# A change to a kernel

A Trainium2 kernel in Tile. Each change is traced through the code before it is run; then its result is given, and at the end why.

## The inputs

From the reference program:

~~~python
D_MODEL = 1024
BATCH = 1
SEQ = 512
DEPTH = 2
N_MIXERS = 3
HEAD_DIM = 64
EPS = 1e-6
NEG_INF = -1e30
A_HEADS = D_MODEL // HEAD_DIM
A_WINDOWS = (128, 512, 2048)
A_DILATIONS = (1, 4, 16)
A_GROUPS = len(A_WINDOWS)
ROPE_THETA = 500000.0
ROPE_DIMS = HEAD_DIM // 4
B_CONV_WIDTH = 3
C_Q_HEADS = D_MODEL // HEAD_DIM
C_KV_HEADS = 4
C_THETA = 10000.0
Q_BLOCK = 128
GRID_W = 64
D_FF = 4 * D_MODEL
N_A = len(range(0, DEPTH, N_MIXERS))
N_B = len(range(1, DEPTH, N_MIXERS))
N_C = len(range(2, DEPTH, N_MIXERS))
kernel_name = "hybrid_dilated_conv_axial_gqa_encoder"
_drawn_inputs = setup_inputs
def setup_inputs(seed: int = 0) -> dict:
    key = jax.random.key(seed)
    ks = jax.random.split(key, 20)
    D, Dh = D_MODEL, HEAD_DIM
    nrm = lambda k, shape, fan_in: jax.random.normal(k, shape, jnp.float32) * (fan_in ** -0.5)
    gain = lambda k, shape: 1.0 + 0.02 * jax.random.normal(k, shape, jnp.float32)
    c_cols = (C_Q_HEADS + 2 * C_KV_HEADS) * Dh
    return {
        "x": jax.random.normal(ks[0], (BATCH, SEQ, D), jnp.float32),
        "norm1": gain(ks[1], (DEPTH, D)),
        "norm2": gain(ks[2], (DEPTH, D)),
        "a_wqkv": nrm(ks[3], (N_A, D, A_GROUPS * 3 * D), D),
        "a_q_gain": gain(ks[4], (N_A, A_GROUPS, Dh)),
        "a_k_gain": gain(ks[5], (N_A, A_GROUPS, Dh)),
        "a_wo": nrm(ks[6], (N_A, D, D), D),
        "b_win": nrm(ks[7], (N_B, D, 3 * D), D),
        "b_conv": nrm(ks[8], (N_B, B_CONV_WIDTH, D), B_CONV_WIDTH),
        "b_wout": nrm(ks[9], (N_B, D, D), D),
        "c_wqkv": nrm(ks[10], (N_C, D, c_cols), D),
        "c_q_gain": gain(ks[11], (N_C, Dh)),
        "c_k_gain": gain(ks[12], (N_C, Dh)),
        "c_wo": nrm(ks[13], (N_C, D, D), D),
        "mlp_w1": nrm(ks[14], (DEPTH, D, D_FF), D),
        "mlp_w2": nrm(ks[15], (DEPTH, D_FF, D), D_FF),
    }
def setup_inputs(seed=0):
    import zlib
    import numpy as np
    out = dict(_drawn_inputs(seed))
    spreads = {}
    factors = {'norm1': 2.676, 'a_q_gain': 8.0, 'a_k_gain': 8.0, 'norm2': 3.435}
    for name, (base, spread) in spreads.items():
        noise = np.random.default_rng([zlib.crc32(name.encode()), seed]).standard_normal(out[name].shape)
        drawn = base * np.exp(spread * noise) if base else spread * noise
        out[name] = __import__('jax').numpy.asarray(drawn.astype(out[name].dtype))
    for name, factor in factors.items():
        out[name] = (out[name] * factor).astype(out[name].dtype)
    return out
~~~

## The kernel

This version passes the check below. Parts that the changes do not touch are left out, as marked.

~~~python
import heapq
from contextlib import ExitStack
import numpy as np
import concourse.bass as bass
import concourse.tile as tile
from concourse import mybir
from concourse._compat import with_exitstack
from concourse.masks import make_identity
F32 = mybir.dt.float32
R32 = mybir.dt.float32r
I32 = mybir.dt.int32
AF = mybir.ActivationFunctionType
ALU = mybir.AluOpType
AX = mybir.AxisListType
PSUM = bass.MemoryType.PSUM
DRAM = bass.MemoryType.DRAM
S = 512
D = 1024
FF = 4096
KT = D // 128
EPS = 1e-6
NEG = -1e30
NPAIR = 8
_C2M = (np.arange(128) + 112) % 128
_KEYC = (32 * np.arange(4)[:, None] + 16 + 16 * (np.arange(128) // 64) + np.arange(128) % 16) % 128
_KEYR = np.arange(128) // 16 % 4
def _constants():
# ... lines 28 to 35 left out
    p = np.arange(128)
    for n, b in enumerate((0, 1, 3)):
        tq = 4 * _C2M[32 * b + p % 32] + p // 32
        tk = np.concatenate([4 * _C2M[_KEYC[j]] + _KEYR for j in ((b - 1, b) if b else (0, 3))])
        m0[:, n] = np.where(np.abs(tq[:, None] - tk[None, :]) <= 64, 0.0, NEG)
    m12 = np.zeros((128, 2, 128), np.float32)
    dm = _C2M[:, None] - _C2M[None, :]
    m12[:, 0] = np.where(np.abs(dm) <= 64, 0.0, NEG)
    m12[:, 1] = np.where(dm % 4 == 0, 0.0, NEG)
    return {"rope": rope.reshape(128, 4, 32), "m0": m0, "m12": m12.reshape(128, 256)}
_P = dict(sqA=0.2, rsA=0.8, mulA=1.8, dmA=0.3, TA=5.2, dT=0.4, sqB=0.2, rsB=0.65, mulB=1.2, dmB=0.2, TB=3.4, S0=0.4, dS=1.0,
          S12=4.4, dS12=0.6, E=(6.6, 8.2), dE=0.2, dN=0.08, P=(9.8, 12.6), dP=0.6, lP=1.2, qA=0, qB=0, pA=2, pB=2, pN=0, vA=0, vB=0)
PLACES = [
    _P, _P, _P, _P,
    dict(sqA=0.1, rsA=0.8, mulA=1.2, dmA=0.3, TA=3.2, dT=0.3, sqB=0.2, rsB=0.65, mulB=1.2, dmB=0.2, TB=2.8, S0=1.6,
         dS=0.56, S12=3.7, dS12=0.37, E=(5.0, 5.38), dE=0.02, dN=0.04, P=(7.0, 8.54), dP=0.4, lP=0.69, qA=0, qB=0, pA=2,
         pB=1, pN=6, vA=0, vB=0),
]
@with_exitstack
def trunk_kernel(ctx, tc, x, norm1, norm2, wqkv, qgain, kgain, wo, win, conv, wout, w1, w2, c_rope, c_m0, c_m12, out):
    nc = tc.nc
    pe, act, dve, pool, sync = nc.tensor, nc.scalar, nc.vector, nc.gpsimd, nc.sync
    ctx.enter_context(tc.manual_schedule())
    def ptile(p, shape, dt, name, **kw):
        return p.tile(shape, dt, name=name, **kw)
    def f32(ap):
        return ap.bitcast(F32)
    blocks, loads = [], []
    tasks = []
    count, clock, now = [0], [0.0], [0.0]
    def at(pos, fn):
        count[0] += 1
        heapq.heappush(tasks, (pos, count[0], fn))
    def after(d, fn):
        at(now[0] + d, fn)
    const = ctx.enter_context(tc.tile_pool(name="const", bufs=1))
    wp = ctx.enter_context(tc.tile_pool(name="wp", bufs=1))
    dram = ctx.enter_context(tc.tile_pool(name="dram", bufs=1, space=DRAM))
    stacks = {}
    def open_pool(key, side="left", **kw):
        es = stacks.setdefault(key, ExitStack())
        return es.enter_context(tc.tile_pool(name=f"{key}{len(stacks)}", side=side, reuse_waits="tile", **kw))
    def close_pool(key):
        stacks.pop(key).close()
    def add_unit(cols, load, stat_mov, nb, alloc, width, done, begin=None, kblocks=((0, 1), (2, 3), (4, 5), (6, 7))):
        unit = {}
        ks = [k for b in kblocks for k in b]
        for i, blk in enumerate(kblocks):
            def emit(ws, blk=blk):
                if blk[0] == ks[0]:
                    if begin:
                        begin()
                    unit["ps"] = [alloc(n) for n in range(nb)]
                ops = []
                for n in range(nb):
                    for kt, (wh, wl) in zip(blk, ws):
                        prs = stat_mov(kt, wh, wl, n)
                        for q, (a, b) in enumerate(prs):
                            def mm(n=n, a=a, b=b, st=(kt == ks[0] and q == 0), sp=(kt == ks[-1] and q == len(prs) - 1)):
                                pe.matmul(unit["ps"][n][:, :width], a, b, start=st, stop=sp)
                                if sp:
                                    done(n, unit["ps"][n])
                            ops.append(mm)
                return ops
            size = len(blk) * nb * width / 2048.0
            blocks.append(dict(first=len(loads), n=len(blk), emit=emit, start=clock[0], size=size))
            clock[0] += size
            for kt in blk:
                loads.append((cols, lambda raw, kt=kt: load(raw, kt)))
    ident = ptile(const, [128, 128], F32, "ident")
    cols = ptile(const, [128, 64], F32, "cols")
    ones = ptile(const, [128, 128], R32, "ones")
    small = ptile(const, [128, 24], F32, "small")
    rcol, epsq, ss0 = (small[:, 4 * i:4 * i + 4] for i in range(3))
    G1, G2, CW, QG, KG = 0, 16, 32, 56, 59
    def rsqrt(y, v, ti, t):
# ... lines 112 to 114 left out
        for _ in range(3):
            dve.tensor_mul(t, y, y)
            dve.scalar_tensor_tensor(t, t, -0.5, v, op0=ALU.mult, op1=ALU.mult)
            dve.scalar_tensor_tensor(y, t, 1.5, y, op0=ALU.add, op1=ALU.mult)
    oTp = open_pool("oT", side="right", bufs=1)
    oT = [ptile(oTp, [128, S], F32, f"oT{p}") for p in range(NPAIR)]
    hgp = open_pool("hgA", side="right", bufs=1)
    hgA = [(ptile(hgp, [128, S], R32, f"hgh{k}"), ptile(hgp, [128, S], R32, f"hgl{k}")) for k in range(KT)]
    ab = open_pool("attn", bufs=1)
    tabA = ptile(ab, [128, 2, 4, 4, 2, 16], F32, "tabA")
    tabB = ptile(ab, [128, 2, 4, 2, 2, 16], F32, "tabB")
    msk0 = ptile(ab, [128, 3, 256], F32, "msk0")
    msk12 = ptile(ab, [128, 256], F32, "msk12")
    rawA = [ptile(ab, [128, 4, 128], F32, f"rawA{r}") for r in range(4)]
    rawB = [ptile(ab, [128, 2, 128], F32, f"rawB{r}") for r in range(4)]
    stA = ptile(ab, [128, 5, 32], F32, "stA")
    stB = ptile(ab, [128, 5, 16], F32, "stB")
    qk = {}
    for nm, w in (("q0", 512), ("k0", 512), ("q1", 512), ("q2", 512), ("k1", 1024), ("k2", 1024)):
        qk[nm] = (ptile(ab, [128, w], R32, nm + "h"), ptile(ab, [128, w], R32, nm + "l"))
    v0 = ptile(ab, [128, 4, 4, 128], R32, "v0")
    sm0 = ptile(ab, [128, 2, 4, 256], F32, "sm0")
    sm12 = ptile(ab, [128, 2, 4, 256], F32, "sm12")
    mxs = ptile(ab, [128, 2, 8, 8], F32, "mxs")
    psG = open_pool("psG", side="right", space=PSUM, bufs=4)
    psT = open_pool("psT", space=PSUM, bufs=3)
    psO = open_pool("psO", space=PSUM, bufs=1)
    xs = dram.tile([KT, 128, S], F32, name="xs")
    v0d = [dram.tile([4, 144, 512], F32, name=f"v0d{i}") for i in range(NPAIR // 2)]
    xr = x[0].rearrange("(m r) d -> m r d", r=4)
    outr = out[0].rearrange("(m r) d -> m r d", r=4)
    wq5 = wqkv[0].rearrange("k (g w n) -> k g w n", g=3, w=3)
    xt = sm0.rearrange("p a b c -> p (a b) c").rearrange("p (h r) c -> p h r c", h=2)
    def xblk(r, kt):
        return xtile[kt // 4][:, r, 128 * (kt % 4):128 * (kt % 4) + 128]
    xtile = [sm0.rearrange("p h b c -> p (h b c)").rearrange("p (r c) -> p r c", r=4),
             sm12.rearrange("p h b c -> p (h b c)").rearrange("p (r c) -> p r c", r=4)]
    def load_x(lo, hi):
        dst = xtile[lo // 512][:, :, lo % 512:lo % 512 + hi - lo]
        sync.dma_start(dst[16:128], xr[0:112, :, lo:hi])
        sync.dma_start(dst[0:16], xr[112:128, :, lo:hi])
    def setup():
        vec = ptile(ab, [16, 128], F32, "vec", tag="tmpO")
        act.dma_start(vec, norm1.rearrange("l (k c) -> (l k) c", c=128))
        load_x(0, 128)
        load_to(1)
# ... lines 161 to 167 left out
        make_identity(nc, ident)
        act.activation(small[:, 12:13], ident[:, 0:1], AF.Exp)
        warm = ptile(psT, [128, 512], F32, "st")
        for i in range(12):
            pe.transpose(warm[:, 128 * (i % 4):128 * (i % 4) + 128], ident, ident)
        pv = ptile(psT, [128, 512], F32, "st")
        pe.transpose(pv[:, :16], vec, ident[:16, :16])
        dve.tensor_copy(cols[:, :16], pv[:, :16])
    def setup2():
        box["v"] = vec = ptile(ab, [64, 128], F32, "vec2", tag="tmpO")
        sync.dma_start(vec[0:16], norm2.rearrange("l (k c) -> (l k) c", c=128))
        sync.dma_start(vec[16:40], conv[0].rearrange("w (k c) -> (w k) c", c=128))
        for h in range(2):
            sync.dma_start(vec[40:43, 64 * h:64 * h + 64], qgain[0])
            sync.dma_start(vec[43:46, 64 * h:64 * h + 64], kgain[0])
        box["gb"] = gb = ptile(ab, [128, 2, 3, 16], F32, "gb", tag="tmpR1", bufs=2)
        box["rope"] = ptile(ab, [128, 4, 32], F32, "rope", tag="tmpR2", bufs=2)
        sync.dma_start(gb[:, 0], qgain[0, :, 0:16].partition_broadcast(128))
        sync.dma_start(gb[:, 1], kgain[0, :, 0:16].partition_broadcast(128))
        sync.dma_start(box["rope"], c_rope)
        sync.dma_start(msk0, c_m0)
        sync.dma_start(msk12, c_m12)
    def tables(ty):
        gb, rope = box["gb"], box["rope"]
        dst, w = (tabA, ty) if ty < 4 else (tabB, ty - 4)
        g = gb[:, ty % 2, ty // 2]
        for h in range(2):
            for a in range(2):
                s = slice(8 * a, 8 * a + 8)
                o = slice(8 * (1 - a), 8 * (1 - a) + 8)
                dve.tensor_mul(dst[:, 0, :, w, h, s], rope[:, :, s], g[:, None, s].to_broadcast([128, 4, 8]))
                dve.tensor_mul(dst[:, 1, :, w, h, s], rope[:, :, 16 + 8 * a:24 + 8 * a],
                               g[:, None, o].to_broadcast([128, 4, 8]))
    def gain_cols():
        pv = ptile(psT, [128, 512], F32, "st")
        pe.transpose(pv[:, :46], box["v"][:46, :], ident[:46, :46])
        dve.tensor_copy(cols[:, 16:62], pv[:, :46])
        for b in (0, 64):
            dve.memset(cols[b:b + 16, QG:QG + 6], 1.0)
        dve.tensor_scalar_mul(cols[:, QG:QG + 3], cols[:, QG:QG + 3], 0.125)
    def zeros(nm, i):
        v = f32(qk[nm][i]).rearrange("p (r h c) -> p r h c", r=4, h=2)
        dve.memset(v[0:64, :, 1], 0.0)
        dve.memset(v[64:128, :, 0], 0.0)
    box = {}
    def x_squares(r, hf):
        sq = ptile(ab, [128, 512], F32, f"sqx{r}{hf}", tag="sq", bufs=2)
        act.activation(sq, xtile[hf][:, r], AF.Square, accum_out=mxs[:, hf, 0, r:r + 1])
    def x_stats():
        dve.tensor_add(ss0, mxs[:, 0, 0, 0:4], mxs[:, 1, 0, 0:4])
        v, ti, t = (mxs[:, 0, 1 + i, 0:4] for i in range(3))
        dve.tensor_scalar(out=v, in0=ss0, scalar1=1.0 / D, scalar2=EPS, op0=ALU.mult, op1=ALU.add)
        dve.tensor_scalar_mul(epsq, v, EPS)
        rsqrt(rcol, v, ti, t)
    def split(hi, lo, src, scale=None, eng=None):
        if scale is None:
            act.copy(hi, src)
            (eng or dve).tensor_sub(lo, src, f32(hi))
        else:
            act.activation(hi, src, AF.Copy, scale=scale)
            dve.scalar_tensor_tensor(lo, src, scale, f32(hi), op0=ALU.mult, op1=ALU.subtract)
    def xT_fill(kt):
        ps = ptile(psT, [128, 512], F32, "st")
        for r in range(4):
            pe.transpose(ps[:, 128 * r:128 * r + 128], xblk(r, kt), ident)
        hi, lo = hgA[kt]
        g = cols[:, G1 + kt:G1 + kt + 1]
        st = ptile(ab, [128, S], F32, f"xst{kt}", tag=f"pt{kt % 3}l")
        act.activation(hi, ps, AF.Copy, scale=g)
        act.copy(st, ps)
        dve.scalar_tensor_tensor(lo, st, g, f32(hi), op0=ALU.mult, op1=ALU.subtract)
        sync.dma_start(xs[kt], st)
    st = [dict() for _ in range(NPAIR)]
    def place(p):
        return PLACES[min(p, 1 + (p + 1) % 2) if p < 6 else p - 3]
    def evacA(p):
        def f(r, ps):
            need("TA", p - 1, 4)
            (dve.tensor_copy if place(p)["vA"] >> r & 1 else act.copy)(rawA[r].rearrange("p a b -> p (a b)"), ps)
            mark("evA", p)
        return f
    def evacQ2(p):
        def f(r, ps):
            need("TB", p - 1, 2)
            (dve.tensor_copy if place(p)["vB"] >> r & 1 else act.copy)(rawB[r].rearrange("p a b -> p (a b)"), ps[:, 0:256])
            mark("evB", p)
        return f
    def evacV(p, c0):
        def f(r, ps):
            if r == 0:
                st[p]["v"] = ptile(vp, [128, 4, 2, 128], R32, "vh"), ptile(vp, [128, 4, 2, 128], R32, "vl")
            split(*(t[:, r].rearrange("p a b -> p (a b)") for t in st[p]["v"]), ps[:, c0:c0 + 256], rcol[:, r:r + 1])
            mark("evV", p)
        return f
    def evacB(p):
        def f(r, ps):
            evacQ2(p)(r, ps)
            evacV(p, 256)(r, ps)
        return f
    def evacC(m):
        def f(r, ps):
            t = ptile(ab, [128, 4, 2, 64], R32, f"v0s{r}", tag="tmpV", bufs=2)
            split(t[:, :, 0], t[:, :, 1], ps[:, 0:256].rearrange("p (h d) -> p h d", h=4), rcol[:, r:r + 1])
            t = f32(t).rearrange("p h s d -> p (h s d)")
            sync.dma_start(v0d[m][r, 0:128], t)
            sync.dma_start(v0d[m][r, 128:144], t[0:16])
            if r == 3:
                after(0.5, load_v0)
        def load_v0():
            need("PV", 2 * m - 1, 8)
            mark("v0", m)
            for a in range(2):
                for r in range(4):
                    sync.dma_start(f32(v0)[64 * a + 16 * r:64 * a + 16 * r + 16].rearrange("p j h c -> p j (h c)"),
                                   v0d[m][r, 16 + 16 * a:144].rearrange("(j c) n -> c j n", c=16)[:, 0:8 - a:2])
        return f
    def norm_sq(raw, stt, ng, r, on_pool):
        n = 64 * ng
        sq = ptile(ab, [128, 512], F32, "sqq", tag="sq", bufs=2)
        v = raw[r].rearrange("p a b -> p (a b)")
        if on_pool:
            pool.tensor_mul(sq[:, :n], v, v)
        else:
            act.activation(sq[:, :n], v, AF.Square)
        dve.tensor_reduce(stt[:, 0, ng * r:ng * r + ng], sq[:, :n].rearrange("p (a b) -> p a b", b=64), op=ALU.add, axis=AX.X)
    def norm_rs(stt, ng):
        dve.scalar_tensor_tensor(stt[:, 1].rearrange("p (r a) -> p r a", r=4), stt[:, 0].rearrange("p (r a) -> p r a", r=4),
                                 1.0 / 64, epsq[:, :, None].to_broadcast([128, 4, ng]), op0=ALU.mult, op1=ALU.add)
        rsqrt(stt[:, 2], stt[:, 1], stt[:, 3], stt[:, 4])
    def norm_mul(raw, stt, ng, tab, r, eng):
        v = raw[r].rearrange("p a (h d) -> p (a h) d", d=64)
        dve.tensor_mul(v, v, stt[:, 2, ng * r:ng * r + ng, None].to_broadcast([128, ng, 64]))
        rot = v[:, :, 0:16]
        t1 = ptile(ab, [128, 8, 16], F32, "tmpR1", bufs=2)
        t2 = ptile(ab, [128, 8, 16], F32, "tmpR2", bufs=2)
        tb = tab.rearrange("p s r w h d -> p s r (w h) d")
        eng.tensor_mul(t1[:, :ng], rot, tb[:, 0, r])
        eng.tensor_mul(t2[:, :ng, 0:8], v[:, :, 8:16], tb[:, 1, r, :, 0:8])
        eng.tensor_mul(t2[:, :ng, 8:16], v[:, :, 0:8], tb[:, 1, r, :, 8:16])
        eng.tensor_add(rot, t1[:, :ng], t2[:, :ng])
    def qk_fill(raw, w, nm, ty):
        ps = ptile(psT, [128, 512], F32, "st")
        for r in range(4):
            o = ps[:, 128 * r:128 * r + 128]
            if nm[1] == "0":
                n = 32 if nm[0] == "q" else 16
                o = ps.rearrange("p (b r c) -> p r b c", r=4, c=n)[:, r]
            pe.transpose(o, raw[r][:, w, :], ident)
        hi, lo = qk[nm]
        g = cols[:, QG + ty // 2 + 3 * (ty % 2):QG + ty // 2 + 3 * (ty % 2) + 1]
        if nm[0] == "q":
            split(hi, lo, ps, g)
        elif nm == "k0":
            for d0, s0, n in ((0, 64, 448), (448, 0, 64)):
                split(hi[:, d0:d0 + n], lo[:, d0:d0 + n], ps[:, s0:s0 + n], g)
        else:
            for h in range(2):
                pp = slice(64 * h, 64 * h + 64)
                pv = ps[pp].rearrange("p (r c) -> p r c", r=4)
                hv, lv = (t[pp].rearrange("p (r h c) -> p r h c", r=4, h=2)[:, :, h] for t in (hi, lo))
                split(hv, lv, pv, g[pp])
    def q0v(t, h, b):
        return t[64 * h:64 * h + 64, 128 * b:128 * b + 128]
    def k0v(t, h, b):
        if b:
            return t[64 * h:64 * h + 64, 128 * (b - 1):128 * (b + 1)]
        return t[64 * h:64 * h + 64].rearrange("p (j c) -> p j c", j=4)[:, 0:4:3]
    def mx(i):
        return mxs[:, :, i].rearrange("p a b -> p (a b)")[:, 0:8] if False else mxs[:, 0, i]
    MX0, MX0S, M12, MN, DEN0, DEN12, DEN0S, RD = range(8)
    def swap(dst, src, hs=slice(0, 2)):
        d = dst.rearrange("p (h b) -> p h b", h=2)[:, hs]
        s = src.rearrange("p (h b) -> p h b", h=2)[:, hs]
        dve.tensor_copy(d, s)
        for a in range(4):
            for b in range(4):
                if a != b:
                    dve.tensor_copy(d[32 * b:32 * b + 32, :, a], s[32 * a:32 * a + 32, :, b])
    def S0(bp):
        ps = [ptile(psT, [128, 512], F32, "st") for _ in range(2)]
        (qh, ql), (kh, kl) = qk["q0"], qk["k0"]
        for b2 in range(2):
            b = 2 * bp + b2
            for q, (a, k) in enumerate(((qh, kh), (qh, kl), (ql, kh))):
                for h in range(2):
                    pe.matmul(ps[h][:, 256 * b2:256 * b2 + 256], q0v(a, h, b), k0v(k, h, b), start=(q == 0), stop=(q == 2))
        for h in range(2):
            for b2 in range(2):
                b = 2 * bp + b2
                dve.tensor_tensor_reduce(out=sm0[:, h, b], in0=ps[h][:, 256 * b2:256 * b2 + 256],
                                         in1=msk0[:, (0, 1, 1, 2)[b]], scale=1.0, scalar=-3.0e38, op0=ALU.add, op1=ALU.max,
                                         accum_out=mx(MX0)[:, 4 * h + b:4 * h + b + 1])
    def S12(r):
        ps = ptile(psT, [128, 512], F32, "st")
        pv = ps.rearrange("p (h g c) -> p h g c", h=2, g=2)
        for g in range(2):
            (qh, ql), (kh, kl) = qk[f"q{g + 1}"], qk[f"k{g + 1}"]
            for q, (a, k) in enumerate(((qh, kh), (qh, kl), (ql, kh))):
                pe.matmul(pv[:, :, g], a[:, 128 * r:128 * r + 128], k[:, 256 * r:256 * r + 256], start=(q == 0), stop=(q == 2))
        for h in range(2):
            c = slice(4 * h + r, 4 * h + r + 1)
            dve.tensor_tensor_reduce(out=sm12[:, h, r], in0=ps[:, 256 * h:256 * h + 256], in1=msk12, scale=1.0,
                                     scalar=mx(MX0S)[:, c], op0=ALU.add, op1=ALU.max, accum_out=mx(M12)[:, c])
    def smax1():
        dve.tensor_scalar_mul(mx(M12), mx(M12), -1.0)
        swap(mx(MN), mx(M12))
    def exps(g, h, b):
        t, m, d = ((sm0, MN, DEN0), (sm12, M12, DEN12))[g]
        c = slice(4 * h + b, 4 * h + b + 1)
        act.activation(t[:, h, b], t[:, h, b], AF.Exp, bias=mx(m)[:, c], accum_out=mx(d)[:, c])
# ... lines 378 to 384 left out
    def pnorm(g, h, b, on_pool):
        t, d = ((sm0, DEN0S), (sm12, RD))[g]
        r = mx(d)[:, 4 * h + b:4 * h + b + 1]
        if on_pool:
            pool.tensor_scalar(out=t[:, h, b], in0=t[:, h, b], scalar1=r, scalar2=1.0, op0=ALU.mult, op1=ALU.mult)
        else:
            dve.tensor_scalar_mul(t[:, h, b], t[:, h, b], r)
    def PT(p, h, i):
        ps = ptile(psT, [128, 512], F32, "st")
        for n in range(4):
            if i < 2:
                j = 2 * i + n // 2
                b, half = (((0, 0), (1, 0)), ((1, 1), (2, 0)), ((2, 1), (3, 0)), ((0, 1), (3, 1)))[j][n % 2]
                src = sm0[:, h, b, 128 * half:128 * half + 128]
            else:
                src = sm12[:, h, n, 128 * (i - 2):128 * (i - 2) + 128]
            pe.transpose(ps[:, 128 * n:128 * n + 128], src, ident)
        k = ptc[0] % 3
        ptc[0] += 1
        hi, lo = ptile(ab, [128, 512], R32, "pth", tag=f"pt{k}h"), ptile(ab, [128, 512], R32, "ptl", tag=f"pt{k}l")
        split(hi, lo, ps)
        st[p]["pt", h, i] = (hi, lo)
    ptc = [0]
    def PV(p, h, i):
        hi, lo = st[p].pop(("pt", h, i))
        if i == 0:
            st[p]["o"] = ptile(psO, [128, 512], F32, "o")
        o = st[p]["o"]
        if i < 2:
            for j in (2 * i, 2 * i + 1):
                ov = o.rearrange("p (r b c) -> p b r c", r=4, c=32)
                ov = ov[:, j:j + 2] if j < 3 else ov[:, 0:4:3]
                stat = v0[:, j, 2 * (p % 2) + h]
                for q, t in enumerate((hi, lo)):
                    pe.matmul(ov, stat, t[:, 256 * (j % 2):256 * (j % 2) + 256], start=(j == 0 and q == 0), stop=False,
                              skip_group_check=True)
        else:
            vh, vl = st[p]["v"]
            for r in range(4):
                c = slice(128 * r, 128 * r + 128)
                for q, (a, t) in enumerate(((vh, hi), (vh, lo), (vl, hi))):
                    pe.matmul(o[0:64, c], a[:, r, i - 2, 64 * h:64 * h + 64], t[:, c], start=False,
                              stop=(i == 3 and r == 3 and q == 2), skip_group_check=True)
        if i == 3:
            t1 = ptile(ab, [64, 512], F32, "tmpO")
            act.copy(t1, o[64:128])
            dve.tensor_add(oT[p][64 * h:64 * h + 64], o[0:64], t1)
    vp = open_pool("vp", bufs=2)
    def load_cols(*parts):
        def f(raw, kt):
            for fn, view in parts:
                sync.dma_start(view(raw), fn(slice(128 * kt, 128 * kt + 128)))
        return f
    def ldA(p):
        def f(raw, kt):
            ks = slice(128 * kt, 128 * kt + 128)
            for g in range(2):
                sync.dma_start(raw[:, 256 * g:256 * g + 256].rearrange("p (w c) -> p w c", w=2),
                               wq5[ks, g, 0:2, 128 * p:128 * p + 128])
        return f
    def ldQ2(p):
        def f(raw, kt):
            ks = slice(128 * kt, 128 * kt + 128)
            sync.dma_start(raw[:, 0:256].rearrange("p (w c) -> p w c", w=2), wq5[ks, 2, 0:2, 128 * p:128 * p + 128])
        return f
    def ldV(p, c0):
        def f(raw, kt):
            ks = slice(128 * kt, 128 * kt + 128)
            sync.dma_start(raw[:, c0:c0 + 256].rearrange("p (g c) -> p g c", g=2), wq5[ks, 1:3, 2, 128 * p:128 * p + 128])
        return f
    def ldB(p):
        def f(raw, kt):
            ldQ2(p)(raw, kt)
            ldV(p, 256)(raw, kt)
        return f
    def ldC(m):
        def f(raw, kt):
            sync.dma_start(raw[:, 0:256], wq5[128 * kt:128 * kt + 128, 0, 2, 256 * m:256 * m + 256])
        return f
    def ps_g(n):
        return ptile(psG, [128, 512], F32, "g")
    def sm_stream(N):
        def f(kt, wh, wl, r):
            hh, hl = (t[:, 128 * r:128 * r + 128] for t in hgA[kt])
            return (hh, wh[:, :N]), (hh, wl[:, :N]), (hl, wh[:, :N])
        return f
    seen = {}
    def mark(name, p):
        seen[name, p] = seen.get((name, p), 0) + 1
    def need(name, p, n):
        assert p < 0 or seen.get((name, p), 0) >= n, f"{name} of pair {p}: {seen.get((name, p), 0)} of {n} issued"
    def attn_tasks(p, tA, tB, c):
        tS = max(tA, tB)
        def put(pos, name, fn, *needs):
            def go():
                for n in needs:
                    need(*n)
                fn()
                mark(name, p)
            at(pos, go)
        for r in range(4):
            put(tA + c["sqA"] + 0.25 * r, "sqA", lambda r=r: norm_sq(rawA, stA, 8, r, r < c["qA"]), ("evA", p, 4))
        put(tA + c["sqA"] + c["rsA"], "rsA", lambda: norm_rs(stA, 8), ("sqA", p, 4))
        for r in range(4):
            put(tA + c["mulA"] + c["dmA"] * r, "mulA", lambda r=r: norm_mul(rawA, stA, 8, tabA, r, pool if r < c["pA"] else dve), ("rsA", p, 1))
        for i, nm in enumerate(("q0", "k0", "q1", "k1")):
            put(tA + c["TA"] + c["dT"] * i, "TA", lambda i=i, nm=nm: qk_fill(rawA, i, nm, i), ("mulA", p, 4),
                ("S0", p - 1, 2), ("S12", p - 1, 4))
        for r in range(4):
            put(tB + c["sqB"] + 0.2 * r, "sqB", lambda r=r: norm_sq(rawB, stB, 4, r, r < c["qB"]), ("evB", p, 4))
        put(tB + c["sqB"] + c["rsB"], "rsB", lambda: norm_rs(stB, 4), ("sqB", p, 4))
        for r in range(4):
            put(tB + c["mulB"] + c["dmB"] * r, "mulB", lambda r=r: norm_mul(rawB, stB, 4, tabB, r, pool if r < c["pB"] else dve), ("rsB", p, 1))
        for i, nm in enumerate(("q2", "k2")):
            put(tB + c["TB"] + c["dT"] * i, "TB", lambda i=i, nm=nm: qk_fill(rawB, i, nm, 4 + i), ("mulB", p, 4),
                ("S12", p - 1, 4))
        for i in range(2):
            put(tS + c["S0"] + c["dS"] * i, "S0", lambda i=i: S0(i), ("TA", p, 4), ("PT", p - 1, 8))
        put(tS + c["S0"] + c["dS"] + 0.1, "X0", lambda: swap(mx(MX0S), mx(MX0)), ("S0", p, 2))
        for r in range(4):
            put(tS + c["S12"] + c["dS12"] * r, "S12", lambda r=r: S12(r), ("TB", p, 2), ("X0", p, 1))
        put(tS + c["S12"] + 3 * c["dS12"] + 0.1, "X12", smax1, ("S12", p, 4))
        for h in range(2):
            s = tS + c["E"][h]
            for n in range(8):
                put(s + c["dE"] * n, f"E{h}", lambda h=h, n=n: exps(1 - n // 4, h, n % 4), ("X12", p, 1))
            s += c["dE"] * 8
            put(s, f"Y{h}", lambda h=h: smax2(h), (f"E{h}", p, 8))
            for n in range(8):
                put(s + 0.05 + c["dN"] * n, f"N{h}", lambda h=h, n=n: pnorm(n // 4, h, n % 4, n >= 8 - c["pN"]), (f"Y{h}", p, 1))
            for n in range(4):
                s = tS + c["P"][h] + c["dP"] * n
                put(s, "PT", lambda h=h, n=n: PT(p, h, n), (f"N{h}", p, 4 + 4 * (n > 1)))
                put(s + c["lP"], "PV", lambda h=h, n=n: PV(p, h, n), ("PT", p, 8) if 4 * h + n == 7 else ("evV", p, 4),
                    ("v0", p // 2, 1))
    K1 = tuple((k,) for k in range(KT))
    K2 = tuple((k, k + 1) for k in range(0, KT, 2))
    at(-1.0, setup)
    for kt in range(KT):
        at(kt - 0.9 if kt else -0.95, lambda kt=kt: xT_fill(kt))
    at(1.5, setup2)
    for i in range(6):
        at(4.0 + 0.4 * i, lambda i=i: tables(i))
    at(5.2, gain_cols)
    for i in range(4):
        at(9.0 + 0.7 * i, lambda i=i: zeros(("k1", "k2")[i // 2], i % 2))
    at(7.0, lambda: dve.memset(f32(ones), 1.0))
    for i in range(8):
        at(3.7 + 0.4 * i, lambda i=i: x_squares(i % 4, i // 4))
    at(7.2, x_stats)
    tA, tB = {}, {}
    for p in range(NPAIR - 1):
        add_unit(512, ldA(p), sm_stream(512), 4, ps_g, 512, evacA(p), kblocks=K1 if p == 0 else K2)
        tA[p] = clock[0]
        add_unit(512, ldB(p), sm_stream(512), 4, ps_g, 512, evacB(p))
        tB[p] = clock[0]
        if p % 2 == 0:
            add_unit(256, ldC(p // 2), sm_stream(256), 4, ps_g, 256, evacC(p // 2))
    p = NPAIR - 1
    add_unit(512, ldA(p), sm_stream(512), 4, ps_g, 512, evacA(p))
    tA[p] = clock[0]
    add_unit(256, ldQ2(p), sm_stream(256), 4, ps_g, 256, evacQ2(p))
    tB[p] = clock[0]
    add_unit(256, ldV(p, 0), sm_stream(256), 4, ps_g, 256, evacV(p, 0))
    tV = clock[0]
    for p in range(NPAIR):
        attn_tasks(p, tA[p], tB[p], place(p))
    state = {}
    def open_trunk():
        hp = open_pool("trunk", bufs=1)
        state["hT"] = [ptile(hp, [128, S], F32, f"hT{k}") for k in range(KT)]
        state["hg"] = [(ptile(hp, [128, S], R32, f"hgBh{k}"), ptile(hp, [128, S], R32, f"hgBl{k}")) for k in range(KT)]
        state["sqa"] = ptile(hp, [128, S], F32, "sqa")
        state["R"] = ptile(hp, [128, S], F32, "R")
        state["hp"] = hp
        state["tp"] = open_pool("trunk", bufs=2)
        for k in range(KT):
            sync.dma_start(state["hT"][k], xs[k])
    def new_h(n, gcol):
        h = state["hT"][n]
# ... lines 565 to 567 left out
        def squares():
            if n == 0:
                state["sq0"] = sq
            else:
                dve.tensor_add(state["sqa"], state["sq0"] if n == 1 else state["sqa"], sq)
        after(0.25, lambda: act.activation(hi, h, AF.Copy, scale=g))
        after(0.5, lambda: dve.scalar_tensor_tensor(lo, h, g, f32(hi), op0=ALU.mult, op1=ALU.subtract))
        after(0.6, lambda: act.activation(sq, h, AF.Square))
        after(0.9, squares)
    def sums(pool_fn):
        hi = ptile(state["tp"], [128, S], R32, "sgh", tag="sgh", bufs=1)
        lo = ptile(state["tp"], [128, S], R32, "sgl", tag="sgl", bufs=1)
        split(hi, lo, state["sqa"])
        def mmf():
# ... lines 582 to 588 left out
    def add_sums(t0):
        box = {}
        at(t0, lambda: box.update(f=sums(ps_m)))
        at(t0 + 0.8, lambda: box["f"]())
    def ld_plain(w, c0, n=512):
        def f(raw, kt):
            sync.dma_start(raw[:, :n], w[128 * kt:128 * kt + 128, c0:c0 + n])
        return f
    def sm_T(acts):
        def f(kt, wh, wl, n):
            ah, al = acts(kt)
            a, b = (t[:, 128 * n:128 * n + 128] for t in (wh, wl))
            return (a, ah), (a, al), (b, ah)
        return f
    def wo_done(half):
        def f(n, ps):
            if half == 0 and n == 0:
                for k in ("vp", "attn"):
                    close_pool(k)
                open_trunk()
            h = state["hT"][4 * half + n]
            dve.tensor_add(h, ps, h)
            new_h(4 * half + n, G2)
            if half == 1 and n == 3:
                for k in ("hgA", "oT", "psM0", "psG"):
                    close_pool(k)
                state["psM"] = open_pool("psM", space=PSUM, bufs=8)
# ... lines 616 to 622 left out
    def ps_m(n):
        return ptile(state["psM"], [128, 512], F32, "g")
    def split_o(k):
        need("PV", k, 8)
        split(*hgA[k], oT[k])
# ... lines 628 to 630 left out
    add_unit(512, ld_plain(wo[0], 0), sm_o, 4, ps_g, 512, wo_done(0), kblocks=((0, 1), (2, 3), (4, 5), (6,), (7,)))
# ... lines 632 to 642 left out
            def f(n, ps):
                zr = ptile(state["tp"], [128, S], F32, "zr")
                zz = ptile(state["tp"], [128, S], F32, "zz")
                hi, lo = state["z"][(u // 2) % 2][4 * (u % 2) + n]
                dve.scalar_tensor_tensor(zr, ps, 0.0, state["R"], op0=ALU.max, op1=ALU.mult)
                after(0.4, lambda: act.activation(zz, zr, AF.Square))
                after(0.6, lambda: act.copy(hi, zz))
                after(0.9, lambda: dve.tensor_sub(lo, zz, f32(hi)))
            return f
        def u1(u):
            add_unit(512, ld_plain(w1[layer], 512 * u), hgm, 4, ps_m, 512, u1_done(u),
                     begin=open_mlp if (u == 0 and layer == 0) else None)
        def u2_done(c, half):
            def f(n, ps):
                a = state["acc"][:, 4 * half + n] if not last else \
                    state["acc"].rearrange("p (r f) c -> p r f c", r=4)[:, n, half]
                if c == 0:
                    act.copy(a, ps)
                elif c < 3:
                    dve.tensor_add(a, ps, a)
                elif not last:
                    dve.tensor_add(state["hT"][4 * half + n], ps, a)
                    new_h(4 * half + n, g_next)
                else:
                    o = ptile(state["tp"], [128, S], F32, "zr")
                    dve.tensor_add(o, ps, a)
                    sync.dma_start(outr[0:112, n, 512 * half:512 * half + 512], o[16:128])
                    act.dma_start(outr[112:128, n, 512 * half:512 * half + 512], o[0:16])
# ... lines 671 to 674 left out
                def sm(kt, wh, wl, r):
                    zh, zl = (t[:, 128 * r:128 * r + 128] for t in zt(kt))
                    return (zh, wh), (zh, wl), (zl, wh)
# ... lines 678 to 695 left out
                def base(n=n):
                    a = state["acc"][:, n]
                    dve.tensor_add(a, a, state["hT"][n])
# ... lines 699 to 712 left out
    def open_gy():
        state["gy"] = state["z"][0]
        state["R2"] = ptile(state["hp"], [128, S], F32, "R2")
    def conv_done(j):
        box = {}
        def f(n, ps):
            tp = state["tp"]
            if j == 0 and n == 0:
                dve.tensor_mul(state["R2"], state["R"], state["R"])
            w = [cols[:, CW + 8 * k + j:CW + 8 * k + j + 1] for k in range(3)]
            if n == 0:
                box["c"] = ptile(tp, [128, S], F32, "zr")
                act.copy(box["c"], ps)
            elif n == 1:
                c = box["c"]
                u = box["u"] = ptile(tp, [128, S], F32, "zz")
                y = box["y"] = ptile(tp, [128, S], F32, "sqh")
                def taps():
                    for k, o0, i0, m in ((0, 128, 0, 384), (0, 1, 384, 15), (0, 17, 400, 111), (0, 0, 511, 1),
                                         (2, 0, 128, 384), (2, 384, 1, 15), (2, 400, 17, 111), (2, 511, 0, 1)):
                        dve.scalar_tensor_tensor(y[:, o0:o0 + m], u[:, i0:i0 + m], w[k], y[:, o0:o0 + m],
                                                 op0=ALU.mult, op1=ALU.add)
                dve.tensor_mul(c, c, ps)
                dve.tensor_mul(u, c, state["R2"])
                after(0.5, lambda: act.activation(y, u, AF.Copy, scale=w[1]))
                after(0.8, taps)
            else:
                y = box["y"]
                hi, lo = state["gy"][j]
                after(1.0, lambda: dve.tensor_mul(y, y, ps))
                after(1.4, lambda: act.copy(hi, y))
                after(1.7, lambda: dve.tensor_sub(lo, y, f32(hi)))
        return f
    def ld_conv(j):
        v = win[0].rearrange("k (s n) -> k s n", s=3)
        def f(raw, kt):
            ks = slice(128 * kt, 128 * kt + 128)
            rv = raw[:, 0:384].rearrange("p (s c) -> p s c", s=3)
            sync.dma_start(rv[:, 0:2], v[ks, 1:3, 128 * j:128 * j + 128])
            sync.dma_start(rv[:, 2], v[ks, 0, 128 * j:128 * j + 128])
# ... lines 753 to 758 left out
        def f(n, ps):
            h = state["hT"][4 * half + n]
            t = ptile(state["tp"], [128, S], F32, "zr")
            dve.tensor_mul(t, ps, state["R"])
            dve.tensor_add(h, h, t)
            new_h(4 * half + n, G2 + 8)
# ... lines 765 to 768 left out
    def run_tasks(pos):
        now[0] = pos
        while tasks and tasks[0][0] <= pos:
            heapq.heappop(tasks)[2]()
    raws, ready = {}, {}
    nload, nprep = [0], [0]
    NRAW, NW = 4, 6
# ... lines 776 to 810 left out
_INS = ["x", "norm1", "norm2", "a_wqkv", "a_q_gain", "a_k_gain", "a_wo", "b_win", "b_conv", "b_wout", "mlp_w1", "mlp_w2"]
def kernel(**inputs):
# ... lines 813 to 818 left out
    for name, a in given.items():
        arrays[f"in_{name}"] = a
        args.append(nc.dram_tensor(f"in_{name}", a.shape, mybir.dt.from_np(a.dtype), kind="ExternalInput").ap())
    out = nc.dram_tensor("out_0", (1, S, D), F32, kind="ExternalOutput").ap()
# ... lines 823 to 827 left out
~~~

## The check

Each version is built for the chip and then run in the instruction-level simulator with its race detector on. The run must end, and the outputs must be finite and agree with the reference within bounds. A version can fail by a data race, a semaphore race, a deadlock, NaN or inf, wrong values, a read of memory that it has not written, or a refusal by the build. The simulator fills memory that was never written with NaN and refuses most reads of bytes that still belong to an earlier tile. Tile gives a tile its slot at its first write; tiles of one tag take their slots in the order in which the code first writes them, while other ready work may be reordered; a deadlock over slots is found when the kernel is built.

## Change 1, to the kernel above

~~~diff
--- before.py
+++ after.py
@@ -46,10 +46,15 @@
 _P = dict(sqA=0.2, rsA=0.8, mulA=1.8, dmA=0.3, TA=5.2, dT=0.4, sqB=0.2, rsB=0.65, mulB=1.2, dmB=0.2, TB=3.4, S0=0.4, dS=1.0,
           S12=4.4, dS12=0.6, E=(6.6, 8.2), dE=0.2, dN=0.08, P=(9.8, 12.6), dP=0.6, lP=1.2, qA=0, qB=0, pA=2, pB=2, pN=0, vA=0, vB=0)
 PLACES = [
-    _P, _P, _P, _P,
-    dict(sqA=0.1, rsA=0.8, mulA=1.2, dmA=0.3, TA=3.2, dT=0.3, sqB=0.2, rsB=0.65, mulB=1.2, dmB=0.2, TB=2.8, S0=1.6,
-         dS=0.56, S12=3.7, dS12=0.37, E=(5.0, 5.38), dE=0.02, dN=0.04, P=(7.0, 8.54), dP=0.4, lP=0.69, qA=0, qB=0, pA=2,
-         pB=1, pN=6, vA=0, vB=0),
+    dict(sqA=0.2, rsA=0.8, mulA=1.5, dmA=0.3, TA=4.3, dT=0.3, sqB=0.2, rsB=0.8, mulB=1.5, dmB=0.3, TB=4.3, S0=0.4, dS=1.0,
+         S12=6.0, dS12=0.4, E=(7.8, 9.4), dE=0.1, dN=0.06, P=(10.8, 14.2), dP=0.6, lP=1.4, qA=0, qB=0, pA=2, pB=2, pN=8,
+         vA=0, vB=0),
+    dict(sqA=0.2, rsA=0.8, mulA=1.5, dmA=0.3, TA=4.3, dT=0.3, sqB=0.2, rsB=0.8, mulB=1.5, dmB=0.3, TB=4.3, S0=0.4, dS=1.0,
+         S12=6.0, dS12=0.4, E=(7.8, 9.4), dE=0.1, dN=0.06, P=(10.8, 14.2), dP=0.6, lP=1.4, qA=0, qB=0, pA=2, pB=2, pN=8,
+         vA=0, vB=0),
+    dict(sqA=0.1, rsA=0.8, mulA=1.2, dmA=0.3, TA=4.2, dT=0.3, sqB=0.1, rsB=0.8, mulB=1.2, dmB=0.3, TB=3.4, S0=1.5, dS=0.6,
+         S12=5.0, dS12=0.3, E=(6.5, 7.2), dE=0.05, dN=0.05, P=(8.6, 10.4), dP=0.4, lP=0.9, qA=0, qB=0, pA=2, pB=2, pN=8,
+         vA=0, vB=0),
 ]
 @with_exitstack
 def trunk_kernel(ctx, tc, x, norm1, norm2, wqkv, qgain, kgain, wo, win, conv, wout, w1, w2, c_rope, c_m0, c_m12, out):
@@ -121,18 +126,15 @@
     hgp = open_pool("hgA", side="right", bufs=1)
     hgA = [(ptile(hgp, [128, S], R32, f"hgh{k}"), ptile(hgp, [128, S], R32, f"hgl{k}")) for k in range(KT)]
     ab = open_pool("attn", bufs=1)
-    tabA = ptile(ab, [128, 2, 4, 4, 2, 16], F32, "tabA")
-    tabB = ptile(ab, [128, 2, 4, 2, 2, 16], F32, "tabB")
+    tabA, tabB = (ptile(ab, [128, 2, 4, 3, 2, 16], F32, f"tab{i}") for i in "AB")
     msk0 = ptile(ab, [128, 3, 256], F32, "msk0")
     msk12 = ptile(ab, [128, 256], F32, "msk12")
-    rawA = [ptile(ab, [128, 4, 128], F32, f"rawA{r}") for r in range(4)]
-    rawB = [ptile(ab, [128, 2, 128], F32, f"rawB{r}") for r in range(4)]
-    stA = ptile(ab, [128, 5, 32], F32, "stA")
-    stB = ptile(ab, [128, 5, 16], F32, "stB")
+    rawA = [ptile(ab, [128, 3, 128], F32, f"rawA{r}") for r in range(4)]
+    rawB = [ptile(ab, [128, 3, 128], F32, f"rawB{r}") for r in range(4)]
+    stA, stB = (ptile(ab, [128, 5, 24], F32, f"st{i}") for i in "AB")
     qk = {}
     for nm, w in (("q0", 512), ("k0", 512), ("q1", 512), ("q2", 512), ("k1", 1024), ("k2", 1024)):
         qk[nm] = (ptile(ab, [128, w], R32, nm + "h"), ptile(ab, [128, w], R32, nm + "l"))
-    v0 = ptile(ab, [128, 4, 4, 128], R32, "v0")
     sm0 = ptile(ab, [128, 2, 4, 256], F32, "sm0")
     sm12 = ptile(ab, [128, 2, 4, 256], F32, "sm12")
     mxs = ptile(ab, [128, 2, 8, 8], F32, "mxs")
@@ -140,7 +142,7 @@
     psT = open_pool("psT", space=PSUM, bufs=3)
     psO = open_pool("psO", space=PSUM, bufs=1)
     xs = dram.tile([KT, 128, S], F32, name="xs")
-    v0d = [dram.tile([4, 144, 512], F32, name=f"v0d{i}") for i in range(NPAIR // 2)]
+    v0d = [dram.tile([4, 128, 2, 2, 64], F32, name=f"v0d{i}") for i in range(NPAIR)]
     xr = x[0].rearrange("(m r) d -> m r d", r=4)
     outr = out[0].rearrange("(m r) d -> m r d", r=4)
     wq5 = wqkv[0].rearrange("k (g w n) -> k g w n", g=3, w=3)
@@ -189,7 +191,7 @@
         sync.dma_start(msk12, c_m12)
     def tables(ty):
         gb, rope = box["gb"], box["rope"]
-        dst, w = (tabA, ty) if ty < 4 else (tabB, ty - 4)
+        dst, w = (tabA, ty) if ty < 3 else (tabB, ty - 3)
         g = gb[:, ty % 2, ty // 2]
         for h in range(2):
             for a in range(2):
@@ -239,47 +241,38 @@
         sync.dma_start(xs[kt], st)
     st = [dict() for _ in range(NPAIR)]
     def place(p):
-        return PLACES[min(p, 1 + (p + 1) % 2) if p < 6 else p - 3]
+        return PLACES[(p > 0) + (p == NPAIR - 1)]
     def evacA(p):
         def f(r, ps):
-            need("TA", p - 1, 4)
-            (dve.tensor_copy if place(p)["vA"] >> r & 1 else act.copy)(rawA[r].rearrange("p a b -> p (a b)"), ps)
+            need("TA", p - 1, 3)
+            (dve.tensor_copy if place(p)["vA"] >> r & 1 else act.copy)(rawA[r].rearrange("p a b -> p (a b)"), ps[:, 0:384])
             mark("evA", p)
         return f
-    def evacQ2(p):
+    def evacB(p):
         def f(r, ps):
-            need("TB", p - 1, 2)
-            (dve.tensor_copy if place(p)["vB"] >> r & 1 else act.copy)(rawB[r].rearrange("p a b -> p (a b)"), ps[:, 0:256])
+            need("TB", p - 1, 3)
+            (dve.tensor_copy if place(p)["vB"] >> r & 1 else act.copy)(rawB[r].rearrange("p a b -> p (a b)"), ps[:, 0:384])
             mark("evB", p)
         return f
-    def evacV(p, c0):
+    def evacV(p):
         def f(r, ps):
             if r == 0:
-                st[p]["v"] = ptile(vp, [128, 4, 2, 128], R32, "vh"), ptile(vp, [128, 4, 2, 128], R32, "vl")
-            split(*(t[:, r].rearrange("p a b -> p (a b)") for t in st[p]["v"]), ps[:, c0:c0 + 256], rcol[:, r:r + 1])
+                st[p]["v"] = ptile(vp, [128, 4, 3, 128], R32, "vh"), ptile(vp, [128, 4, 3, 128], R32, "vl")
+            split(*(t[:, r].rearrange("p a b -> p (a b)") for t in st[p]["v"]), ps[:, 0:384], rcol[:, r:r + 1])
             mark("evV", p)
-        return f
-    def evacB(p):
-        def f(r, ps):
-            evacQ2(p)(r, ps)
-            evacV(p, 256)(r, ps)
-        return f
-    def evacC(m):
-        def f(r, ps):
-            t = ptile(ab, [128, 4, 2, 64], R32, f"v0s{r}", tag="tmpV", bufs=2)
-            split(t[:, :, 0], t[:, :, 1], ps[:, 0:256].rearrange("p (h d) -> p h d", h=4), rcol[:, r:r + 1])
-            t = f32(t).rearrange("p h s d -> p (h s d)")
-            sync.dma_start(v0d[m][r, 0:128], t)
-            sync.dma_start(v0d[m][r, 128:144], t[0:16])
             if r == 3:
-                after(0.5, load_v0)
-        def load_v0():
-            need("PV", 2 * m - 1, 8)
-            mark("v0", m)
-            for a in range(2):
-                for r in range(4):
-                    sync.dma_start(f32(v0)[64 * a + 16 * r:64 * a + 16 * r + 16].rearrange("p j h c -> p j (h c)"),
-                                   v0d[m][r, 16 + 16 * a:144].rearrange("(j c) n -> c j n", c=16)[:, 0:8 - a:2])
+                after(0.4, move_v0)
+        def move_v0():
+            v0 = st[p]["v0"] = ptile(vp, [128, 4, 2, 128], R32, "v0")
+            for i, t in enumerate(st[p]["v"]):
+                for h in range(2):
+                    sync.dma_start(v0d[p][:, :, h, i].rearrange("r c d -> c r d"), f32(t)[:, :, 0, 64 * h:64 * h + 64])
+            for j in range(4):
+                for a in range(2):
+                    c = (32 * j + 16 + 16 * a) % 128
+                    sync.dma_start(f32(v0)[64 * a:64 * a + 64, j].rearrange("p h c -> p (h c)"),
+                                   v0d[p][:, c:c + 16].rearrange("r c h s d -> r c (h s d)"))
+            mark("v0", p)
         return f
     def norm_sq(raw, stt, ng, r, on_pool):
         n = 64 * ng
@@ -414,7 +407,7 @@
             for j in (2 * i, 2 * i + 1):
                 ov = o.rearrange("p (r b c) -> p b r c", r=4, c=32)
                 ov = ov[:, j:j + 2] if j < 3 else ov[:, 0:4:3]
-                stat = v0[:, j, 2 * (p % 2) + h]
+                stat = st[p]["v0"][:, j, h]
                 for q, t in enumerate((hi, lo)):
                     pe.matmul(ov, stat, t[:, 256 * (j % 2):256 * (j % 2) + 256], start=(j == 0 and q == 0), stop=False,
                               skip_group_check=True)
@@ -423,7 +416,7 @@
             for r in range(4):
                 c = slice(128 * r, 128 * r + 128)
                 for q, (a, t) in enumerate(((vh, hi), (vh, lo), (vl, hi))):
-                    pe.matmul(o[0:64, c], a[:, r, i - 2, 64 * h:64 * h + 64], t[:, c], start=False,
+                    pe.matmul(o[0:64, c], a[:, r, i - 1, 64 * h:64 * h + 64], t[:, c], start=False,
                               stop=(i == 3 and r == 3 and q == 2), skip_group_check=True)
         if i == 3:
             t1 = ptile(ab, [64, 512], F32, "tmpO")
@@ -435,31 +428,13 @@
             for fn, view in parts:
                 sync.dma_start(view(raw), fn(slice(128 * kt, 128 * kt + 128)))
         return f
-    def ldA(p):
+    def ld_qkv(p, *parts):
         def f(raw, kt):
-            ks = slice(128 * kt, 128 * kt + 128)
-            for g in range(2):
-                sync.dma_start(raw[:, 256 * g:256 * g + 256].rearrange("p (w c) -> p w c", w=2),
-                               wq5[ks, g, 0:2, 128 * p:128 * p + 128])
-        return f
-    def ldQ2(p):
-        def f(raw, kt):
-            ks = slice(128 * kt, 128 * kt + 128)
-            sync.dma_start(raw[:, 0:256].rearrange("p (w c) -> p w c", w=2), wq5[ks, 2, 0:2, 128 * p:128 * p + 128])
-        return f
-    def ldV(p, c0):
-        def f(raw, kt):
-            ks = slice(128 * kt, 128 * kt + 128)
-            sync.dma_start(raw[:, c0:c0 + 256].rearrange("p (g c) -> p g c", g=2), wq5[ks, 1:3, 2, 128 * p:128 * p + 128])
-        return f
-    def ldB(p):
-        def f(raw, kt):
-            ldQ2(p)(raw, kt)
-            ldV(p, 256)(raw, kt)
-        return f
-    def ldC(m):
-        def f(raw, kt):
-            sync.dma_start(raw[:, 0:256], wq5[128 * kt:128 * kt + 128, 0, 2, 256 * m:256 * m + 256])
+            for at0, g, w in parts:
+                src = wq5[128 * kt:128 * kt + 128, g, w, 128 * p:128 * p + 128]
+                n = src.shape[1] if len(src.shape) == 3 else 1
+                dst = raw[:, 128 * at0:128 * (at0 + n)]
+                sync.dma_start(dst.rearrange("p (n c) -> p n c", n=n) if n > 1 else dst, src)
         return f
     def ps_g(n):
         return ptile(psG, [128, 512], F32, "g")
@@ -474,7 +449,7 @@
     def need(name, p, n):
         assert p < 0 or seen.get((name, p), 0) >= n, f"{name} of pair {p}: {seen.get((name, p), 0)} of {n} issued"
     def attn_tasks(p, tA, tB, c):
-        tS = max(tA, tB)
+        tS = tB
         def put(pos, name, fn, *needs):
             def go():
                 for n in needs:
@@ -483,26 +458,26 @@
                 mark(name, p)
             at(pos, go)
         for r in range(4):
-            put(tA + c["sqA"] + 0.25 * r, "sqA", lambda r=r: norm_sq(rawA, stA, 8, r, r < c["qA"]), ("evA", p, 4))
-        put(tA + c["sqA"] + c["rsA"], "rsA", lambda: norm_rs(stA, 8), ("sqA", p, 4))
+            put(tA + c["sqA"] + 0.25 * r, "sqA", lambda r=r: norm_sq(rawA, stA, 6, r, r < c["qA"]), ("evA", p, 4))
+        put(tA + c["sqA"] + c["rsA"], "rsA", lambda: norm_rs(stA, 6), ("sqA", p, 4))
         for r in range(4):
-            put(tA + c["mulA"] + c["dmA"] * r, "mulA", lambda r=r: norm_mul(rawA, stA, 8, tabA, r, pool if r < c["pA"] else dve), ("rsA", p, 1))
-        for i, nm in enumerate(("q0", "k0", "q1", "k1")):
+            put(tA + c["mulA"] + c["dmA"] * r, "mulA", lambda r=r: norm_mul(rawA, stA, 6, tabA, r, pool if r < c["pA"] else dve), ("rsA", p, 1))
+        for i, nm in enumerate(("q0", "k0", "q1")):
             put(tA + c["TA"] + c["dT"] * i, "TA", lambda i=i, nm=nm: qk_fill(rawA, i, nm, i), ("mulA", p, 4),
                 ("S0", p - 1, 2), ("S12", p - 1, 4))
         for r in range(4):
-            put(tB + c["sqB"] + 0.2 * r, "sqB", lambda r=r: norm_sq(rawB, stB, 4, r, r < c["qB"]), ("evB", p, 4))
-        put(tB + c["sqB"] + c["rsB"], "rsB", lambda: norm_rs(stB, 4), ("sqB", p, 4))
+            put(tB + c["sqB"] + 0.25 * r, "sqB", lambda r=r: norm_sq(rawB, stB, 6, r, r < c["qB"]), ("evB", p, 4))
+        put(tB + c["sqB"] + c["rsB"], "rsB", lambda: norm_rs(stB, 6), ("sqB", p, 4))
         for r in range(4):
-            put(tB + c["mulB"] + c["dmB"] * r, "mulB", lambda r=r: norm_mul(rawB, stB, 4, tabB, r, pool if r < c["pB"] else dve), ("rsB", p, 1))
-        for i, nm in enumerate(("q2", "k2")):
-            put(tB + c["TB"] + c["dT"] * i, "TB", lambda i=i, nm=nm: qk_fill(rawB, i, nm, 4 + i), ("mulB", p, 4),
+            put(tB + c["mulB"] + c["dmB"] * r, "mulB", lambda r=r: norm_mul(rawB, stB, 6, tabB, r, pool if r < c["pB"] else dve), ("rsB", p, 1))
+        for i, nm in enumerate(("k1", "q2", "k2")):
+            put(tB + c["TB"] + c["dT"] * i, "TB", lambda i=i, nm=nm: qk_fill(rawB, i, nm, 3 + i), ("mulB", p, 4),
                 ("S12", p - 1, 4))
         for i in range(2):
-            put(tS + c["S0"] + c["dS"] * i, "S0", lambda i=i: S0(i), ("TA", p, 4), ("PT", p - 1, 8))
+            put(tS + c["S0"] + c["dS"] * i, "S0", lambda i=i: S0(i), ("TA", p, 3), ("PT", p - 1, 8))
         put(tS + c["S0"] + c["dS"] + 0.1, "X0", lambda: swap(mx(MX0S), mx(MX0)), ("S0", p, 2))
         for r in range(4):
-            put(tS + c["S12"] + c["dS12"] * r, "S12", lambda r=r: S12(r), ("TB", p, 2), ("X0", p, 1))
+            put(tS + c["S12"] + c["dS12"] * r, "S12", lambda r=r: S12(r), ("TB", p, 3), ("X0", p, 1))
         put(tS + c["S12"] + 3 * c["dS12"] + 0.1, "X12", smax1, ("S12", p, 4))
         for h in range(2):
             s = tS + c["E"][h]
@@ -516,7 +491,7 @@
                 s = tS + c["P"][h] + c["dP"] * n
                 put(s, "PT", lambda h=h, n=n: PT(p, h, n), (f"N{h}", p, 4 + 4 * (n > 1)))
                 put(s + c["lP"], "PV", lambda h=h, n=n: PV(p, h, n), ("PT", p, 8) if 4 * h + n == 7 else ("evV", p, 4),
-                    ("v0", p // 2, 1))
+                    ("v0", p, 1))
     K1 = tuple((k,) for k in range(KT))
     K2 = tuple((k, k + 1) for k in range(0, KT, 2))
     at(-1.0, setup)
@@ -530,23 +505,16 @@
         at(9.0 + 0.7 * i, lambda i=i: zeros(("k1", "k2")[i // 2], i % 2))
     at(7.0, lambda: dve.memset(f32(ones), 1.0))
     for i in range(8):
-        at(3.7 + 0.4 * i, lambda i=i: x_squares(i % 4, i // 4))
-    at(7.2, x_stats)
+        at(2.9 + 0.3 * i, lambda i=i: x_squares(i % 4, i // 4))
+    at(6.2, x_stats)
     tA, tB = {}, {}
-    for p in range(NPAIR - 1):
-        add_unit(512, ldA(p), sm_stream(512), 4, ps_g, 512, evacA(p), kblocks=K1 if p == 0 else K2)
+    for p in range(NPAIR):
+        add_unit(384, ld_qkv(p, (0, 0, slice(0, 2)), (2, 1, 0)), sm_stream(384), 4, ps_g, 384, evacA(p),
+                 kblocks=K1 if p == 0 else K2)
         tA[p] = clock[0]
-        add_unit(512, ldB(p), sm_stream(512), 4, ps_g, 512, evacB(p))
+        add_unit(384, ld_qkv(p, (0, 1, 1), (1, 2, slice(0, 2))), sm_stream(384), 4, ps_g, 384, evacB(p))
         tB[p] = clock[0]
-        if p % 2 == 0:
-            add_unit(256, ldC(p // 2), sm_stream(256), 4, ps_g, 256, evacC(p // 2))
-    p = NPAIR - 1
-    add_unit(512, ldA(p), sm_stream(512), 4, ps_g, 512, evacA(p))
-    tA[p] = clock[0]
-    add_unit(256, ldQ2(p), sm_stream(256), 4, ps_g, 256, evacQ2(p))
-    tB[p] = clock[0]
-    add_unit(256, ldV(p, 0), sm_stream(256), 4, ps_g, 256, evacV(p, 0))
-    tV = clock[0]
+        add_unit(384, ld_qkv(p, (0, slice(0, 3), 2)), sm_stream(384), 4, ps_g, 384, evacV(p))
     for p in range(NPAIR):
         attn_tasks(p, tA[p], tB[p], place(p))
     state = {}
~~~

### Trace

1. Hunks in order.
 - PLACES: three position dicts instead of five entries.
 - Allocations: `tabA`/`tabB`, `rawA`/`rawB`, `stA`/`stB` become equal thirds; `v0` leaves `ab`. `v0d` becomes 8 DRAM tiles [4,128,2,2,64].
 - `tables`: split at `ty < 3`. `place`: index 0, 1 or 2.
 - Evacuation: 384 columns; `evacC` and tag `tmpV` go; `evacV` holds three V groups and calls `move_v0`, which makes `v0` in `vp`.
 - `PV`: `st[p]["v0"][:, j, h]` and `i - 1`.
 - Loaders: `ld_qkv`. `attn_tasks`: counts 3, ng 6, `tS = tB`.
 - `x_squares` and `x_stats` move earlier. Three units of width 384 per pair; `tV` is removed.

2. Column contents. Unit A has parts (0, g0, w 0:2) and (2, g1, w0), giving q0, k0, q1. Unit B has (0, g1, w1) and (1, g2, w 0:2), giving k1, q2, k2. `qk_fill` names are ("q0","k0","q1") with ty 0..2 and ("k1","q2","k2") with ty 3..5. The gain column is QG + ty//2 + 3*(ty%2): for ty=3 it is QG+4, the k gain of group 1; for ty=4 it is QG+2; for ty=5 it is QG+5. `tables` uses `gb[:, ty % 2, ty // 2]`, the same order, and w = ty or ty-3. Contents agree.

3. Loader shapes. For (2,1,0), src is [128,128], so n=1 and dst is raw[:,256:384]. For slice(0,2), src.shape is [128,2,128], dst raw[:,0:256] seen as [128,2,128]. For V, src is [128,3,128] and dst is 384 wide. Every one of the 384 columns is written before `wh[:, :384]` is used. The split into wh/wl is in left-out lines (`prep_to`); a 384-wide raw is already used by `ld_conv`.

4. Norm shapes with ng=6. n=384 fits `sq` of 512. `stt[:, 0, 6r:6r+6]` ends at 24 for r=3, the declared width. `norm_rs` views 24 as (4,6). `tb` merges w=3 and h=2 to 6, matching t1[:, :6]. Legal.

5. Clock. A unit is 8*4*384/2048 = 6, so tA = 18p+6, tB = 18p+12, V ends at 18p+18. All units end at 144. The old sum was 7*16+4*4+16 = 144, the same, so later positions do not shift.

6. Are the needs met for pair 0? evA completes by 6; sqA 6.2..6.95, rsA 7.0, mulA 7.5..8.4, TA 10.3..10.9. sqB 12.2..12.95, rsB 13.0, mulB 13.5..14.4, TB 16.3..16.9. S0 12.4 and 13.4 after TA; X0 13.5; S12 18.0..19.2 after TB; X12 19.3. E0 19.8..20.5, Y0 20.6, N0 20.65..21.07, PT from 22.8. E1 21.2..21.9, Y1 22.0, N1 22.05..22.47, PT h1 from 26.2. No assertion trips.

7. Middle pair, p=3: tA=60, tB=66. evacA (about 59) needs TA of pair 2, last at 46.9. TA(3) at 64.3 needs S12(2), last at 55.2. S0(3) at 66.4 needs 8 PT of pair 2, last at 48+16.0=64.0. evacB needs TB(2), last at 52.9. Satisfied.

8. Last pair: tA=132, tB=138. sqA 132.1..132.85, rsA 132.9, mulA 133.2..134.1, TA 136.2..136.8; S0 139.5, 140.1; X0 140.2; TB 141.4..142.0; S12 143.0..143.9; X12 144.0; E0 144.5, Y0 144.9, N0 144.95..145.3; E1 145.2, Y1 145.6, N1 145.65..146.0; PT 146.6..147.8 and 148.4..149.6; PV 147.5..148.7 and 149.3..150.5. PT(6) ended at 136.0. Ordered.

9. Does `split_o(7)`, which needs 8 PV of pair 7, come too early? The old last PV was at 140+8.54+1.2+0.69 = 150.43; the new one is at 150.5. The block for k=7 starts at 151. The exact position is in left-out lines, so whether the shift of 0.07 matters cannot be checked. The same lines might name `tV`; no printed line does.

10. Slots of `pt{k}` (one buffer each). Pairs 0..6: PT offsets 10.8, 11.4, 12.0, 12.6, 14.2, 14.8, 15.4, 16.0; PV 12.2, 12.8, 13.4, 14.0, 15.6... The fourth PT (12.6) follows PV 0 (12.2); the eighth (16.0) follows PV 4 (15.6). Last pair: fourth 9.8 after 9.5, eighth 11.6 after 11.3. `psO`: h0 ends 14.0, h1 starts 15.6; last pair 10.7 against 11.3. No slot cycle.

11. `vp`, two buffers. evacV(p+2) first writes near 18p+53; PV(p) ends at 18p+29.4. `v0` of p+2 comes later still. Closed by `put(s + c["lP"], "PV", ...)`.

12. When is `v0` ready? evacV r=3 is at 18p+18; `after(0.4, move_v0)` gives 18p+18.4. First PV is 18p+24.2, for p=7 147.5 against 144.4. `need("v0", p, 1)` holds.

13. `move_v0` contents. Writes: v0d[p][:, :, h, i] as c r d, [128,4,64], from t[:, :, 0, 64h:64h+64], [128,4,64]. All h, i, r, c are filled before any read. Reads: c=(32j+16+16a)%128, giving for j=0 16 and 32, for j=3 112 and 0; c+16 never exceeds 128. Partition 64a+16r+cc gets row c+cc of stream r, which is `_KEYC` and `_KEYR`. Columns are (s d), so hi lands in output 0:64 and lo in 64:128, as `PV` adds. Write then read of v0d passes through a pool tile, so the completion wait is generated. The Trainium skill's page on DMA demands that wait on completion, and tile tracking supplies it.

14. Destination [64,256] against source [4,16,256]: are unequal shapes accepted? Element counts are equal, 16384, and order is the same. The SBUF side keeps partitions in dim 0 only. The Trainium skill does not say whether the builder wants equal ranks; some risk of refusal stays.

15. `PV` with `i - 1`: i=2 takes group 1, i=3 group 2, of a three-group tile. Correct.

16. x reads. `x_squares` at 2.9..3.8 (half 0) and 4.1..5.0 (half 1). The loads other than `load_x(0, 128)` are in left-out lines; `setup` runs at -1. `x_stats` at 6.2 precedes `norm_rs` at 7.0. `tables` end at 6.0, before norm_mul takes tmpR1 at 7.5. `zeros` end at 11.1, before k1 is filled at 16.3.

17. Space in bytes per partition. const 1376; raw and weights, taken as (4+12)*2048 = 32768; oT 16384; hgA 32768. ab: tabs 6144, masks 4096, raws 12288, st 960, qk 32768, sm 16384, mxs 512, tmpO 2048, tmpR 2048, sq 4096, pt 12288, together 93632. vp: 2*(6144*2+4096) = 32768. Total 209696, against about 212992: 3296 spare. Before it was 205600. It fits, if the weight pool is as assumed.

18. All `pnorm` now go to pool, with SBUF operands and a [128,1] scalar: legal, the form already existed. PSUM stays at 4+3+1 banks.

19. Weighing: no printed line yields a fault. The riskiest new access is the v0 gather; its row arithmetic is closed by `c = (32 * j + 16 + 16 * a) % 128`. Residual risks are the unequal DMA ranks, the 3296-byte margin, and left-out positions. The forecast is a pass.

Verdict before the run: it passes the check (chance of passing: 81 in 100).

### Result

The version read memory that it had not written, or went out of bounds.

~~~text
RuntimeError: Attempt to read data for sbuf tensor hgh4_91 (id: 26) accessed memory that's uninitialized
~~~

## Trying a fix

The message names `hgh4`, the high half of `hgA[4]`; 91 and id 26 are tensor labels. `xT_fill(4)` alone first writes it, at 4 - 0.9 = 3.1. Pair 0's unit A uses `K1`, and its blocks shrank from 4*512/2048 = 1 to 4*384/2048 = 0.75, through `add_unit(384, ...)`. Block 4 therefore starts at 3.0, and its first matmuls are issued before the fill. Blocks 1 to 3 start at 0.75, 1.5 and 2.25, after fills at 0.1, 1.1 and 2.1; blocks 5 to 7, at 3.75, 4.5 and 5.25, precede fills at 4.1, 5.1 and 6.1. The repair must give every fill a position ahead of its block. Moving the fills keeps the three equal units; widening the blocks would not. The same slip at 5 to 7 is mended by the same line.

~~~diff
--- before.py
+++ after.py
@@ -497,5 +497,5 @@
     at(-1.0, setup)
     for kt in range(KT):
-        at(kt - 0.9 if kt else -0.95, lambda kt=kt: xT_fill(kt))
+        at(0.75 * kt - 0.65 if kt else -0.95, lambda kt=kt: xT_fill(kt))
     at(1.5, setup2)
     for i in range(6):
~~~

Fills 1 to 7 now stand at 0.1, 0.85, up to 4.6, each 0.65 before its block at 0.75 to 5.25, so `hgA` is written first. No tile or byte is added. The remaining risk is that x loads in the left-out part of `setup` are issued later than the earlier fills. The build already completed, so the `need` assertions, space and DMA shapes held; wrong values behind this fault remain possible but unlikely. Chance of passing: 88 in 100.

The patched version passed the check.

The run confirms that fills placed ahead of blocks 1 to 7 cure the fault: each write of `hgA` is issued before its reads. Nothing of the change is given up, though the lead is 0.65 instead of 0.9. The one line moved six fills, those for kt = 2 to 7; the fill for kt = 1 stays at 0.1. The run does not show 0.65 to be the least lead that works. The patched version was not run on a chip.

## Why change 1 failed

The deciding rule comes from the check: a matmul's read of bytes that were never written fails. Dependency tracking cannot make a read wait for a write that is issued after it. In the passing kernel a block size of 1 kept the fills for kt = 1 to 7 ahead of their blocks by 0.9. On a chip (not run) the matmuls would multiply whatever bytes SBUF held, giving wrong q, k values for pair 0.

The trace in hindsight. Step 5 derived the shorter unit, "A unit is 8*4*384/2048 = 6", and used it only for the ends of units and the later positions. "so later positions do not shift" fits the total of 144, but says nothing of the blocks inside the first unit. No step visited `xT_fill`, the writer of `hgA`. Step 3 checked `raw`, the source of the other operand of the same matmul, and stopped there; step 16 covered `x_squares`, `x_stats`, `tables` and `zeros` but passed over the fill. Step 19's "no printed line yields a fault" is therefore false: the printed `kt - 0.9` against the printed `size` formula yields it.

The lines that call `run_tasks` and emit the blocks are left out, so that tasks and blocks are interleaved by position is taken from `run_tasks` and the `start` field; the message for `hgh4` and the patched run agree with it.

Step 6 also has a slip that does not decide the case: with `E=(7.8, 9.4)` and tS = 12, E1 stands at 21.4 to 22.1, Y1 at 22.2 and N1 at 22.25 to 22.67, each 0.2 later than written. The order holds all the same.

The refusal risk left open in step 14 did not materialise: the patched version passed with `move_v0` unchanged. The byte sum in step 17 recounts to 209696.

To carry over. When a change alters the width or size of units on a position clock, recompute the start of every block and compare it with each producer task still placed by a fixed formula, including producers outside the diff. An unchanged total does not show that the blocks within it stayed put.
